# A change to a kernel

A Trainium2 kernel in Tile. Each change is traced through the code before it is run; then its result is given, and at the end why.

## The inputs

From the reference program:

~~~python
D_MODEL = 1024
BATCH = 1
SEQ = 1024
DEPTH = 2
EPS = 1e-6
GRID_W = 64
D_MIX = D_MODEL
HEAD_DIM = 64
ATT_HEADS = (D_MIX // 2) // HEAD_DIM
ATT_KV_HEADS = 2
ATT_GROUP = ATT_HEADS // ATT_KV_HEADS
ATT_WIDTH = ATT_HEADS * HEAD_DIM
KV_WIDTH = ATT_KV_HEADS * HEAD_DIM
ATT_SCALE = HEAD_DIM ** -0.5
Q_BLOCK = 128
ROPE_THETA = 10000.0
ROPE_AXIS_DIM = HEAD_DIM // 2
HGRN_WIDTH = D_MIX // 4
HGRN_DK = 64
HGRN_DV = 64
HGRN_HEADS = HGRN_WIDTH // HGRN_DV
HGRN_CHUNK = 16
CONV_WIDTH = D_MIX - ATT_WIDTH - HGRN_WIDTH
CONV_KERNEL = 31
CONV_PAD = (CONV_KERNEL - 1) // 2
D_FF = 4 * D_MODEL
IN_COLS = ATT_WIDTH + 2 * KV_WIDTH + 5 * HGRN_WIDTH + 2 * CONV_WIDTH
kernel_name = "hybrid_parallel_heads_encoder"
_drawn_inputs = setup_inputs
def setup_inputs(seed: int = 0) -> dict:
    key = jax.random.key(seed)
    ks = jax.random.split(key, 16)
    n = lambda k, shape: jax.random.normal(k, shape, jnp.float32)
    return {
        "x": n(ks[0], (BATCH, SEQ, D_MODEL)),
        "w_in": n(ks[1], (DEPTH, D_MODEL, IN_COLS)) * D_MODEL ** -0.5,
        "w_out": n(ks[2], (DEPTH, D_MIX, D_MODEL)) * D_MIX ** -0.5,
        "norm_mix": 1.0 + 0.05 * n(ks[3], (DEPTH, D_MODEL)),
        "norm_mlp": 1.0 + 0.05 * n(ks[4], (DEPTH, D_MODEL)),
        "q_norm": 1.0 + 0.05 * n(ks[5], (DEPTH, HEAD_DIM)),
        "k_norm": 1.0 + 0.05 * n(ks[6], (DEPTH, HEAD_DIM)),
        "hgrn_lb_fwd": 0.5 * n(ks[7], (DEPTH, HGRN_WIDTH)),
        "hgrn_lb_bwd": 0.5 * n(ks[8], (DEPTH, HGRN_WIDTH)),
        "hgrn_norm": 1.0 + 0.05 * n(ks[9], (DEPTH, HGRN_WIDTH)),
        "conv_w": n(ks[10], (DEPTH, CONV_KERNEL, CONV_WIDTH)) * CONV_KERNEL ** -0.5,
        "conv_b": 0.02 * n(ks[11], (DEPTH, CONV_WIDTH)),
        "conv_ln_g": 1.0 + 0.05 * n(ks[12], (DEPTH, CONV_WIDTH)),
        "conv_ln_b": 0.02 * n(ks[13], (DEPTH, CONV_WIDTH)),
        "w_mlp_in": n(ks[14], (DEPTH, D_MODEL, D_FF)) * D_MODEL ** -0.5,
        "w_mlp_out": n(ks[15], (DEPTH, D_FF, D_MODEL)) * D_FF ** -0.5,
    }
def setup_inputs(seed=0):
    import zlib
    import numpy as np
    out = dict(_drawn_inputs(seed))
    spreads = {}
    factors = {'q_norm': 8.0, 'k_norm': 8.0, 'hgrn_norm': 2.9, 'conv_b': 3.613, 'conv_ln_b': 7.071}
    for name, (base, spread) in spreads.items():
        noise = np.random.default_rng([zlib.crc32(name.encode()), seed]).standard_normal(out[name].shape)
        drawn = base * np.exp(spread * noise) if base else spread * noise
        out[name] = __import__('jax').numpy.asarray(drawn.astype(out[name].dtype))
    for name, factor in factors.items():
        out[name] = (out[name] * factor).astype(out[name].dtype)
    return out
~~~

## The kernel

This version passes the check below. Parts that the changes do not touch are left out, as marked.

~~~python
from contextlib import ExitStack
import numpy as np
import concourse.bass as bass
import concourse.tile as tile
from concourse import mybir
from concourse._compat import with_exitstack
F32 = mybir.dt.float32
F32R = mybir.dt.float32r
I32 = mybir.dt.int32
U8 = mybir.dt.uint8
AF = mybir.ActivationFunctionType
ALU = mybir.AluOpType
AX = mybir.AxisListType
P = 128
L = 1024
DM = 1024
KT = DM // P
DFF = 4096
DEPTH = 2
ZT = 20
EPS = 1e-6
CK = 31
CPAD = 15
LEVELS = (2, 4, 8, 16, 32, 64)
NPAIR = DFF // P // 2
SG = 4
NAMES = ("M1", "M2", "M5", "M3", "M6", "M7", "M4")
ZORDER = (16, 18, 17, 19, 6, 10, 12, 14, 8, 5, 4, 0, 1, 2, 3, 7, 11, 13, 15, 9)
PAR = {}
_n = 0
for _name, _w in (
    ("nmix", 8), ("nmlp", 8), ("qn", 1), ("kn", 1), ("lbf", 2), ("lbb", 2), ("hn", 2),
    ("cw", 2 * CK), ("cb", 2), ("lg", 2), ("lb", 2),
):
    PAR[_name] = (_n, _w)
    _n += _w
NPAR = _n
@with_exitstack
def tile_hybrid_trunk(
    ctx: ExitStack,
    tc: tile.TileContext,
    xin: bass.AP,
# ... lines 43 to 51 left out
):
    nc = tc.nc
    cnt = [0]
    def nm(s):
        cnt[0] += 1
        return f"{s}_{cnt[0]}"
    class Pool:
        def __init__(self, name, side="left", space=None):
            self.st = ExitStack()
            kw = {} if space is None else {"space": space}
            if space is None:
                kw["side"] = side
            self.p = self.st.enter_context(tc.tile_pool(name=nm(name), bufs=1, **kw))
        def t(self, shape, tag, bufs=1, dt=F32):
            return self.p.tile(list(shape), dt, tag=tag, name=nm(tag), bufs=bufs)
        def close(self):
            self.st.close()
    dram = Pool("dram", space=bass.MemoryType.DRAM)
    psum = Pool("psum", space=bass.MemoryType.PSUM)
    cst = Pool("cst")
    wp = Pool("wp")
    sp_ = Pool("sp")
    for p in (dram, psum, cst, wp, sp_):
        ctx.callback(p.close)
    mixd = dram.t([4, P, L], "mixd")
    xd = dram.t([KT, P, L], "xd")
    qd = dram.t([4, P, L], "qd")
    kd = dram.t([P, L], "kd")
    gd = dram.t([2, P, L], "gd")
    xmd = dram.t([KT, P, L], "xmd")
    ad = dram.t([DFF // P // 2, 7, P, 512], "ad")
    def ps2():
        return psum.t([P, 2, 512], "S2", bufs=2)
    def psc():
        return psum.t([P, 512], "c", bufs=2)
    def pse():
        return psum.t([P, 512], "e", bufs=2)
    def tmp(shape=(P, L), dt=F32):
        return sp_.t(shape, "tmp", bufs=4, dt=dt)
    def x8(shape=(P, L), dt=F32):
        return sp_.t(shape, "x8", bufs=8, dt=dt)
    par = cst.t([P, DEPTH, NPAR], "par")
    cons = cst.t([P, 260], "cons")
    masks = cst.t([P, len(LEVELS), P], "masks", dt=U8)
    ident = cons[:, 0:128]
    hsel = cons[:, 128:130]
    ones = cons[:, 130:131]
    mean_w = cons[:, 131:132]
    same_head = cons[:, 132:260]
    def pv(l, name, i=0, w=1):
        o, n = PAR[name]
        return par[:, l, o + i : o + i + w]
    lbt = cst.t([P, DEPTH, 2, 2], "lbt")
    oml = cst.t([P, DEPTH, 2, 2], "oml")
    e_ = cst.t([P, DEPTH, 2, 2], "lbe")
    m_ = cst.t([P, 2, 2], "lbm")
    def lower_bounds():
# ... lines 109 to 112 left out
        for l in range(DEPTH):
            nc.vector.tensor_tensor(e_[:, l], lbv[l], m_, op=ALU.subtract)
        nc.scalar.activation(e_, e_, AF.Exp)
        nc.vector.tensor_tensor(m_, e_[:, 0], e_[:, 1], op=ALU.add)
        nc.vector.reciprocal(m_, m_)
        for l in range(DEPTH):
            nc.vector.tensor_tensor(e_[:, l], e_[:, l], m_, op=ALU.mult)
        nc.vector.tensor_tensor(lbt[:, 0], e_[:, 0], e_[:, 0], op=ALU.subtract)
        nc.vector.tensor_tensor(m_, e_[:, 0], e_[:, 1], op=ALU.add)
        nc.vector.tensor_tensor(lbt[:, 1], m_, e_[:, 0], op=ALU.subtract)
        nc.vector.tensor_scalar(oml, lbt, -1.0, 1.0, op0=ALU.mult, op1=ALU.add)
    def rstd(src, n, scale):
        a = cst.t([P, 16], "nwa", bufs=2)[:, :n]
        y = cst.t([P, 16], "nwy", bufs=3)[:, :n]
        t = cst.t([P, 16], "nwt", bufs=2)[:, :n]
        nc.vector.tensor_scalar(a, src, scale, EPS, op0=ALU.mult, op1=ALU.add)
        nc.vector.tensor_scalar(y.bitcast(I32), a.bitcast(I32), -0.5, 1597463007.0, op0=ALU.mult, op1=ALU.add)
        for _ in range(3):
            nc.vector.scalar_tensor_tensor(t, y, -0.5, y, op0=ALU.mult, op1=ALU.mult)
            nc.vector.tensor_tensor(t, t, a, op=ALU.mult)
            nc.vector.scalar_tensor_tensor(y, t, 1.5, y, op0=ALU.add, op1=ALU.mult)
        return y
    def tok_sums(dst, src, rhs):
        n = rhs.shape[1]
        for tt in range(8):
            nc.tensor.matmul(
                dst[:, tt * n : (tt + 1) * n], src[:, tt * P : (tt + 1) * P], rhs, start=True, stop=True
            )
    def widen(compact, heads):
        w = tmp((P, 8, heads, P // heads))
        nc.scalar.activation(
            w,
            compact.rearrange("p (a b) -> p a b", b=heads).unsqueeze(3).to_broadcast([P, 8, heads, P // heads]),
            AF.Copy,
        )
        return w.rearrange("p a b c -> p a (b c)")
    def flip(w, half):
        b = pse()
        for q in range(4):
            nc.tensor.transpose(b[:, q * P : (q + 1) * P], w[:, half * 4 + q], ident)
        return b
# ... lines 154 to 157 left out
    def wnext(ahead=2):
        wahead(ahead + 1)
        return wready.pop(0)
    def wahead(n):
        while wsrc and len(wready) < n:
            wready.append(wtile(*wsrc.pop(0)))
    def wtile(src, eng):
        raw = wp.t([P, 1024], "raw", bufs=2)
        nc.sync.dma_start(raw, src)
        hi = wp.t([P, 1024], "whi", bufs=3, dt=F32R)
        lo = wp.t([P, 1024], "wlo", bufs=3, dt=F32R)
        nc.scalar.activation(hi, raw, AF.Copy)
        eng.tensor_tensor(lo, raw, hi.bitcast(F32), op=ALU.subtract)
        return hi, lo
    def split(x, hi, lo, g=None, eng=nc.vector):
        if g is None:
            nc.scalar.activation(hi, x, AF.Copy)
            eng.tensor_tensor(lo, x, hi.bitcast(F32), op=ALU.subtract)
        else:
            nc.scalar.activation(hi, x, AF.Copy, scale=g)
            nc.vector.scalar_tensor_tensor(lo, x, g, hi.bitcast(F32), op0=ALU.mult, op1=ALU.subtract)
    def dense(*a):
        drain(dense_steps(*a))
    def dense_steps(zp, whi, wlo, xs, order=range(KT)):
        order = list(order)
        for k in order:
# ... lines 184 to 193 left out
    def norm_stats(ssq):
        sp = pse()
        tok_sums(sp, ssq, ones)
        rc = cst.t([P, 8], "Rc", bufs=2)
        nc.vector.tensor_copy(rc, rstd(sp[:, 0:8], 8, 1.0 / DM))
        w = widen(rc, 1)
        rb = sp_.t([P, L], "Rb")
        for h in range(2):
            nc.scalar.activation(rb[:, h * 512 : (h + 1) * 512], flip(w, h), AF.Copy)
        return rc, rb
    class Norm:
        def __init__(self, gain, ssq=None):
            self.xs, self.gain, self.order, self.sums = [None] * KT, gain, [], 0
            self.ssq = tmp() if ssq is None else ssq
        def add(self, k, x, sq=True):
            xh = xsp.t([P, L], "xs", bufs=16, dt=F32R)
            xl = xsp.t([P, L], "xs", bufs=16, dt=F32R)
            split(x, xh, xl, self.gain(k))
            self.xs[k] = (xh, xl)
            self.order.append(k)
            if sq:
                self.square(x)
        def square(self, x, eng=nc.gpsimd):
            if self.sums == 0:
                nc.scalar.activation(self.ssq, x, AF.Square)
            else:
                sq = tmp()
                nc.scalar.activation(sq, x, AF.Square)
                eng.tensor_tensor(self.ssq, self.ssq, sq, op=ALU.add)
            self.sums += 1
        def done(self):
            self.rc, self.rb = norm_stats(self.ssq)
            return self.rc, self.rb
        def sum_rows(self):
            all_ones = tmp((P, P))
            nc.gpsimd.memset(all_ones, 1.0)
            for half in halves(self.ssq):
                s = pse()
                nc.tensor.matmul(s, all_ones, half, start=True, stop=True)
                nc.scalar.activation(half, s, AF.Copy)
            return self.ssq
    def halves(t):
        return t[:, 0:512], t[:, 512:1024]
    def drain(gen):
        for _ in gen:
            pass
# ... lines 240 to 247 left out
        norm.add(k, xk[k], sq=False)
# ... lines 249 to 251 left out
    for l in range(DEPTH):
        src_d = xin if l == 0 else xd
        xs = norm.xs
        hg = Pool("hg", side="right")
        zcols = list(ZORDER)
        def norm_now(got=[]):
            if not got:
                got.append(norm.done())
            return got[0]
        def zsteps(col, then):
            assert zcols.pop(0) == col
            whi, wlo = wnext()
            if col == ZORDER[2]:
                zp = [psc(), psc()]
            else:
                zp = ps2()
            yield from dense_steps(zp, whi, wlo, xs, norm.order)
            then(zp if type(zp) is list else zp.rearrange("p a b -> p (a b)"))
            yield
        def ztile(col):
            got = []
            drain(zsteps(col, got.append))
            return got[0]
        def evac(zp, dst):
            rb = norm_now()[1]
            if type(zp) is list:
                for o, z, b in zip(halves(dst), zp, halves(rb)):
                    nc.vector.tensor_tensor(o, z, b, op=ALU.mult)
            else:
                nc.vector.tensor_tensor(dst, zp, rb, op=ALU.mult)
# ... lines 282 to 313 left out
        def conv_all():
            yield from conv(0)
            yield from conv(1)
            yield from conv_tail(ys)
# ... lines 318 to 353 left out
        class Hgrn:
            def __init__(self, ls, mid=lambda: None):
                self.ls = ls
                X = self.X = hg.t([P, 4, L], "X")
                T = self.T = hg.t([P, 2, L], "T")
# ... lines 359 to 424 left out
            def scores(self, lev):
                X = self.X
# ... lines 427 to 457 left out
            def core(self):
# ... lines 459 to 491 left out
                for d in range(2):
                    U = pse()
# ... lines 494 to 564 left out
        def rope(x):
            sh = tmp()
            nc.vector.stream_shuffle(sh, x, swap)
            nc.gpsimd.tensor_tensor(x, x, ropeC, op=ALU.mult)
            nc.vector.tensor_tensor(sh, sh, ropeS, op=ALU.mult)
            nc.vector.tensor_tensor(x, x, sh, op=ALU.add)
        VS = []
        def vpart(zp):
            v = tmp()
            evac(zp, v)
            yield
            VS[:] = [x8((P, 8, P), dt=F32R) for _ in range(2)]
            for hf in range(2):
# ... lines 578 to 582 left out
                for g in range(2):
# ... lines 584 to 588 left out
                    )
        def kpart(zp):
            kz = tmp()
            evac(zp, kz)
# ... lines 593 to 606 left out
        nqc = cst.t([P, 4, 16], "nqc")
        def qpart(zp, j):
            qz = tmp()
            sq = tmp()
# ... lines 611 to 626 left out
        def qkv():
            rest = []
            def start(part):
                rest.append(part)
                next(part)
            for col, part in [(5, vpart), (4, kpart)] + [(j, lambda zp, j=j: qpart(zp, j)) for j in range(4)]:
                for k, _ in enumerate(zsteps(col, lambda zp: start(part(zp)))):
                    if k == 2 and rest:
                        drain(rest.pop(0))
                    yield
            drain(rest.pop(0))
# ... lines 638 to 644 left out
        KH, KL = [], []
        def keys(g):
            kk = tmp()
            nc.sync.dma_start(kk[0:64], kd[64 * g : 64 * g + 64])
            nc.sync.dma_start(kk[64:128], kd[64 * g : 64 * g + 64])
            kh = x8(dt=F32R)
            kl = x8(dt=F32R)
            split(kk, kh, kl)
            KH.append(kh)
            KL.append(kl)
        units = [(h, half, qt) for h in range(8) for half in range(2) for qt in range(4)]
        QSs, Ps, PTs, mrs = {}, {}, {}, {}
        def att_query(hf):
# ... lines 658 to 664 left out
            QS = ap_.t([P, 512], "QS", bufs=2, dt=F32R) if QS is None else QS.bitcast(F32R)
# ... lines 666 to 669 left out
        def att_scores(u):
            h, half, qt = units[u]
            j, hh, g = h // 2, h % 2, h // 4
            S = ps2()
            qs = QSs[u // 4][:, qt * P : (qt + 1) * P]
            for kk, first in ((KH[g], True), (KL[g], False)):
                for hb in range(2):
                    nc.tensor.matmul(
                        S[:, hb, :], qs, kk[:, hb * 512 : (hb + 1) * 512], start=first, stop=not first
                    )
            mx = cst.t([P, 4], "mx", bufs=4)
            ci = (half * 4 + qt) * 2 + hh
            if u == 0:
                Pt = x8((P, 2, 512))
            elif u == 1:
                Pt = hg.t([P, 2, 512], "m4", bufs=5)
            else:
                Pt = ap_.t([P, 2, 512], "P", bufs=3)
            nc.vector.tensor_scalar(
                Pt, S, nqc[:, j, ci : ci + 1], 3.0e38, op0=ALU.mult, op1=ALU.min, accum_out=mx[:, 1:2]
            )
            nc.scalar.activation(Pt, Pt, AF.Exp, bias=mx[:, 1:2], scale=-1.0, accum_out=mx[:, 2:3])
            nc.vector.reciprocal(mx[:, 3:4], mx[:, 2:3])
            nc.gpsimd.tensor_scalar(Pt, Pt, mx[:, 3:4], 0.0, op0=ALU.mult, op1=ALU.add)
            Ps[u] = Pt
        att_query(0)
# ... lines 696 to 698 left out
        drain(cg)
        xsp.close()
        ap_ = Pool("att")
        keys(1)
        def att_flip(u, hb):
# ... lines 704 to 709 left out
            for q in range(4):
                nc.tensor.transpose(t[:, q * P : (q + 1) * P], Pt[:, hb, q * P : (q + 1) * P], ident)
            hi = ph[:, :, (u % 2) * P : (u % 2 + 1) * P]
            lo = pl[:, :, (u % 2) * P : (u % 2 + 1) * P]
            src = t.rearrange("p (a b) -> p a b", a=4)
            nc.scalar.activation(hi, src, AF.Copy)
            nc.vector.tensor_tensor(lo, src, hi.bitcast(F32), op=ALU.subtract)
        PVs = {}
        def att_values(pr, hb):
            h, half, _ = units[pr * 2]
            j, hh, g = h // 2, h % 2, h // 4
            if j not in mrs:
                mrs[j] = x8()
            if pr % 2 == 0 and hb == 0:
                PVs[0] = pse()
            pvp = PVs[0]
            cs = slice((pr % 2) * 256, (pr % 2) * 256 + 256)
            n = 0
            for kb in range(4):
                for pt in PTs[(pr, hb)]:
                    nc.tensor.matmul(
                        pvp[:, cs], VS[g][:, hb * 4 + kb, :], pt[:, kb, :],
                        start=hb == 0 and n == 0, stop=hb == 1 and n == 7,
                    )
                    n += 1
            if pr % 2 == 1 and hb == 1:
                rows = slice(64 * hh, 64 * hh + 64)
                ot = tmp((P, 2, 512))
                nc.scalar.activation(ot[rows, 0], pvp[64:128], AF.Copy)
                nc.scalar.activation(ot[rows, 1], pvp[0:64], AF.Copy)
                nc.gpsimd.tensor_tensor(
                    mrs[j][rows, half * 512 : half * 512 + 512], ot[rows, 0], ot[rows, 1], op=ALU.add
                )
        mixs = [None] * KT
        def mix_split(k, raw, pool, tag, bufs, eng=nc.vector):
            mh = pool.t([P, L], tag, bufs=bufs, dt=F32R)
            ml = pool.t([P, L], tag, bufs=bufs, dt=F32R)
            split(raw, mh, ml, eng=eng)
            mixs[k] = (mh, ml)
        NU = len(units)
        mxp = None
        todo = [6, 7, 4, 5]
        for u in range(NU):
            if u % 4 == 0 and u + 4 < NU:
                att_query(u // 4 + 1)
            if u + 2 < NU:
# ... lines 756 to 759 left out
            att_flip(u, 1)
            if gen is not None and u % 2 == 0:
                try:
                    next(gen)
                except StopIteration:
                    gen = None
                    hg.close()
                    mxp = Pool("mx", side="right")
            if mxp is not None:
                if todo:
                    k = todo.pop(0)
                    mr = tmp()
                    nc.sync.dma_start(mr, mixd[(k - 4) % 4])
                    mix_split(k, mr, mxp, "mx", 14)
                for j in (0, 1):
                    if u >= 16 * j + 18 and mixs[j] is None:
                        mix_split(j, mrs[j], mxp, "mx", 14)
        att_values(NU // 2 - 1, 0)
        att_values(NU // 2 - 1, 1)
        ap_.close()
        xsp = Pool("xs")
        mix_split(2, mrs[2], mxp, "mx", 14)
        mix_split(3, mrs[3], xsp, "xs", 16)
        xT = []
        norm = Norm(lambda k: None, sp_.t([P, L], "Rb"))
        for j in range(KT):
            xt = tmp()
            nc.sync.dma_start(xt, src_d[j])
            whi, wlo = wnext(min(2, KT - 1 - j))
            zp = ps2()
            dense(zp, whi, wlo, mixs, (6, 7, 4, 5, 0, 1, 2, 3))
            nc.vector.tensor_tensor(xt, xt, zp.rearrange("p a b -> p (a b)"), op=ALU.add)
            nc.sync.dma_start(xmd[j], xt)
            if j < KT - 1:
                norm.square(xt)
            xT.append(x8())
            nc.scalar.activation(xT[j], xt, AF.Copy, scale=pv(l, "nmlp", j))
        mxp.close()
        mtp = Pool("mt", side="right")
        xs = norm.xs
        last_l = l == DEPTH - 1
        def m_t():
            return mtp.t([P, L], "m", bufs=14)
        def b_t():
            return xsp.t([P, L], "xs", bufs=16)
        def ordered(e, i):
            if chain is not None:
                if e in chain:
                    tc.add_manual_dep(i.ins, chain[e].name, mybir.DependencyInfo(
                        mybir.DependencyClass.NoSync, mybir.DependencyReason.DATA), reason="order")
                chain[e] = i.ins
        def parts(src, box):
            hi, lo = halves(box.bitcast(F32R))
            if type(src) is tuple:
                s = tmp((P, 512))
                ordered("p", nc.gpsimd.tensor_tensor(s, *src, op=ALU.add))
                src = s
            ordered("a", nc.scalar.activation(hi, src, AF.Copy))
            ordered("v", nc.vector.tensor_tensor(lo, src, hi.bitcast(F32), op=ALU.subtract))
            return hi, lo
        chain = {}
        def add(dst, a, b):
            nc.gpsimd.tensor_tensor(dst, a, b, op=ALU.add)
        def sub(dst, a, b):
            ordered("p", nc.gpsimd.tensor_tensor(dst, a, b, op=ALU.subtract))
        PASSES = ((0, 0), (0, 1), (1, 0))
        def store_half(p, name, t):
            nc.sync.dma_start(ad[p, NAMES.index(name)], t)
        PASSES = ((0, 0), (0, 1), (1, 0))
        def store_halves(p, names, t):
            for n, h in zip(names, halves(t)):
                nc.sync.dma_start(ad[p, NAMES.index(n)], h)
        def side(p, o, c, d):
            (b11, b12), (b21, b22) = halves(o[0]), halves(o[1])
            (t1, t2), (t3, t4) = halves(c), halves(d)
            nc.sync.dma_start(ad[p, NAMES.index("M1")], b11)
            store_halves(p, ("M2", "M3"), o[1])
            nc.gpsimd.tensor_tensor(t1, b12, b11, op=ALU.subtract)
            nc.gpsimd.tensor_tensor(t2, b22, t1, op=ALU.subtract)
            store_halves(p, ("M5", "M6"), c)
            nc.gpsimd.tensor_tensor(t4, b21, t2, op=ALU.subtract)
            nc.gpsimd.tensor_tensor(t3, b22, b12, op=ALU.subtract)
            store_halves(p, ("M7", "M4"), d)
        R4 = range(4)
        def unit(kh, n, kt):
            return xT[4 * kh + kt][:, n * 512 : (n + 1) * 512]
        BC, B = {}, {}
        def x_parts(name):
            if name == "M1":
                B[1] = [unit(0, 0, kt) for kt in R4]
                BC[name] = [parts(B[1][kt], b_t()) for kt in R4]
                B[2] = [unit(0, 1, kt) for kt in R4]
            elif name == "M2":
                B[3] = [unit(1, 0, kt) for kt in R4]
                BC[name] = [parts(B[3][kt], b_t()) for kt in R4]
                B[4] = [unit(1, 1, kt) for kt in R4]
            elif name == "M5":
                BC[name] = []
                for kt in R4:
                    nc.vector.tensor_tensor(B[1][kt], B[2][kt], B[1][kt], op=ALU.subtract)
                    BC[name].append(parts(B[1][kt], b_t()))
            elif name == "M3":
                BC[name] = [parts(B[4][kt], m_t()) for kt in R4]
            elif name == "M6":
                for kt in R4:
                    sub(B[2][kt], B[4][kt], B[2][kt])
                    nc.vector.tensor_tensor(B[4][kt], B[4][kt], B[1][kt], op=ALU.subtract)
                BC[name] = [parts(B[4][kt], m_t()) for kt in R4]
            elif name == "M4":
                for kt in R4:
                    sub(B[3][kt], B[3][kt], B[4][kt])
                BC[name] = [parts(B[3][kt], m_t()) for kt in R4]
            else:
                BC[name] = [parts(B[2][kt], m_t() if kt < 2 else b_t()) for kt in R4]
        def w_split(name, a11, a12, a21, a22, box):
            if name == "M3":
                sub(a12, a12, a11)
            src = {"M1": a11, "M2": a12, "M5": (a21, a22), "M6": a11, "M3": a12, "M4": a22, "M7": a21}[name]
            both = parts(src, box)
            if name == "M5":
                sub(a21, a11, a21)
                sub(a11, a22, a21)
            return both
        wflip = [0]
        def w_box():
            wflip[0] += 1
            return wp.t([P, 1024], "whi" if wflip[0] % 2 else "wlo", bufs=3)
        raws, WC = {}, {}
        def load_pair(p):
            raws[p] = []
            for i in range(2):
                t = wp.t([P, 1024], "raw", bufs=2) if p % 2 == 0 else b_t()
                nc.sync.dma_start(t, w1[l, 2 * p + i])
                raws[p].append(t)
        def spare(p, first=False):
            return tmp() if p % 2 == 0 or p == 1 and first else x8()
        def w_parts(p, name):
            (a11, a12), (a21, a22) = halves(raws[p][0]), halves(raws[p][1])
            WC[p, name] = w_split(name, a11, a12, a21, a22, w_box())
        st = {}
        def scaled(eng, dst, src, h):
            eng.tensor_tensor(dst, src, r2[:, h * 512 : (h + 1) * 512], op=ALU.mult)
        def product(p, name):
            d = st.setdefault(p, {})
            if name in ("M1", "M5"):
                d["P" if name == "M1" else "R"] = psc() if name == "M1" else pse()
            elif name == "M2":
                d["Q"], d["S"] = (lambda t: (t[:, 0, :], t[:, 1, :]))(ps2())
            bank = d[{"M1": "P", "M6": "P", "M7": "P", "M2": "Q", "M4": "S", "M5": "R", "M3": "R"}[name]]
            w = WC.pop((p, name))
            n = 0
            for kt in R4:
                for i, j in PASSES:
                    nc.tensor.matmul(
                        bank, w[i][:, kt * P : (kt + 1) * P], BC[name][kt][j],
                        start=n == 0 and name not in ("M6", "M7", "M3"), stop=n == 11,
                        skip_group_check=True,
                    )
                    n += 1
            def join(m, h, a, b):
                o = d["o"][m][:, h * 512 : (h + 1) * 512]
                nc.vector.tensor_tensor(o, a, b, op=ALU.add)
                nc.scalar.activation(o, o, AF.Relu)
                nc.scalar.activation(o, o, AF.Square)
                if p >= NPAIR - SG:
                    scaled(nc.vector, o, o, h)
                return o
            if name == "M1":
                d["m1"], d["r5"] = halves(spare(p, True))
                nc.scalar.activation(d["m1"], bank, AF.Copy)
            elif name == "M2":
                d["o"] = [spare(p), spare(p)]
                store_half(p, "M1", join(0, 0, bank, d["m1"]))
            elif name == "M5":
                nc.scalar.activation(d["r5"], bank, AF.Copy)
            elif name == "M3":
                nc.scalar.activation(d["m1"], bank, AF.Copy)
            elif name == "M6":
                b11, b12 = halves(d["o"][0])
                join(0, 1, bank, d["m1"])
                d["t"] = halves(x8()) + halves(x8())
                nc.vector.tensor_tensor(d["t"][0], b12, b11, op=ALU.subtract)
                store_half(p, "M5", d["t"][0])
            elif name == "M7":
                t1, t2, t3, t4 = d["t"]
                nc.scalar.activation(d["m1"], bank, AF.Copy)
                b12, b22 = d["o"][0][:, 512:1024], join(1, 1, bank, d["r5"])
                b21 = join(1, 0, d["S"], d["m1"])
                store_half(p, "M3", b22)
                store_half(p, "M2", b21)
                nc.vector.tensor_tensor(t2, b22, t1, op=ALU.subtract)
                nc.gpsimd.tensor_tensor(t3, b22, b12, op=ALU.subtract)
                nc.gpsimd.tensor_tensor(t4, b21, t2, op=ALU.subtract)
                for n, t in (("M6", t2), ("M7", t3), ("M4", t4)):
                    store_half(p, n, t)
        ORDER = ("M1", "M5", "M2", "M3", "M6", "M4", "M7")
        seq = [(p, n) for n in ORDER for p in range(2)] + [(p, n) for p in range(2, NPAIR) for n in ORDER]
        WT, AS, CB = {}, {}, {}
        def load2(sg, i):
            for q in range(SG):
                t = m_t() if i == 1 else x8() if sg > 0 else b_t() if q > 1 else wp.t([P, 1024], "raw", bufs=2)
                nc.sync.dma_start(t, w2[l, 2 * (sg * SG + q) + i])
                WT[q, i] = t
        def load_a(sg, name):
            for h in range(2):
                t = b_t() if sg == 0 and name == "M1" else m_t()
                q = sg * SG + 2 * h
                nc.sync.dma_start(
                    t.rearrange("p (q t) -> p q t", q=2),
                    ad[q : q + 2, NAMES.index(name)].rearrange("q p t -> p q t"),
                )
                yield from halves(t)
        NG = NPAIR // SG
        def parts2(sg, name, q):
            if q == 0 and sg > 0 and name in ("M1", "M2"):
                load2(sg, 0 if name == "M1" else 1)
            if q == 0:
                for n in (name, NAMES[(NAMES.index(name) + 1) % 7]):
                    g = sg + (n == "M1" and name == "M4")
                    if (g, n) not in AS and g < NG:
                        AS[g, n] = list(load_a(g, n))
            a11, a21 = halves(WT[q, 0])
            if name != "M1":
                a12, a22 = halves(WT[q, 1])
            else:
                a12, a22 = None, None
            if q < 2 or q == 2 and (name not in ("M2", "M7") or sg == NG - 1):
                boxes = b_t(), b_t()
            elif q == 2:
                boxes = tmp(), tmp()
            else:
                boxes = wp.t([P, 1024], "whi", bufs=3), wp.t([P, 1024], "wlo", bufs=3)
            CB[sg, name, q] = (
                w_split(name, a11, a12, a21, a22, boxes[0]), parts(AS[sg, name][q], boxes[1])
            )
        AHEAD = 4
        nload, nsplit = 0, 0
        for k, (p, name) in enumerate(seq):
            while nload < NPAIR and nload <= max(1, p + 1):
                load_pair(nload)
                nload += 1
            while nsplit < len(seq) and nsplit <= k + AHEAD:
                if seq[nsplit][1] not in BC:
                    x_parts(seq[nsplit][1])
                w_parts(*seq[nsplit])
                nsplit += 1
            product(p, name)
            if k == 14 - AHEAD:
                chain = None
            if k == 1:
                norm.square(xt)
            if k == 18:
                r2 = norm.sum_rows()
            if 40 <= k < 48:
                sl = r2[:, (k - 40) * P : (k - 39) * P]
                nc.vector.tensor_scalar(sl, sl, 1.0 / DM, EPS, op0=ALU.mult, op1=ALU.add)
                nc.vector.reciprocal(sl, sl)
            if k == len(seq) - 10:
                load2(0, 0)
                AS[0, "M1"] = list(load_a(0, "M1"))
            if k == len(seq) - 4:
                chain = {}
                for q in R4:
                    parts2(0, "M1", q)
            if k == len(seq) - 3:
                load2(0, 1)
        if not last_l:
            norm = Norm(lambda k: pv(l + 1, "nmix", k))
        acc = {}
        def quad(m, h, dt):
            return acc[m, dt][:, h * 512 : (h + 1) * 512]
        def residual(m, h):
            for i in range(2):
                t = m_t()
                k = 4 * m + 2 * i
                nc.sync.dma_start(
                    t.rearrange("p (q t) -> p q t", q=2),
                    xmd[k : k + 2, :, h * 512 : (h + 1) * 512].rearrange("q p t -> p q t"),
                )
                yield from halves(t)
        stages = [(sg, n) for sg in range(DFF // P // 2 // SG) for n in NAMES]
        bank = {}
        TARGET = {
            "M1": ((0, 0),), "M2": ((0, 0),), "M6": ((0, 1),), "M4": ((1, 0),), "M7": ((1, 0), (1, 1)),
            "M5": ((1, 1),), "M3": ((0, 1),),
        }
        LAST = {"M2": (0, 0), "M6": (0, 1), "M7": (1, 1), "M4": (1, 0)}
        FETCH = {"M1": (0, 0), "M3": (0, 1), "M6": (1, 1), "M7": (1, 0)}
        nparts, seen, res = 4, set(), {}
        for k, (sg, name) in enumerate(stages):
            final = sg == stages[-1][0]
            if sg == NG - 2 and name in FETCH:
                res[FETCH[name]] = list(residual(*FETCH[name]))
            if name == "M1":
                two = [ps2(), ps2()]
                bank["P"] = [two[dt % 2][:, dt // 2, :] for dt in R4]
            elif name in ("M2", "M4", "M5"):
                bank["Q"] = [psc() if dt % 2 else pse() for dt in R4]
            banks = bank["P" if name in ("M1", "M6", "M7") else "Q"]
            if final and name == "M4":
                wahead(2)
            for dt in R4:
                while nparts < min(4 * len(stages), 4 * k + dt + 8):
                    parts2(*stages[nparts // 4], nparts % 4)
                    nparts += 1
                n = 0
                for q in range(SG):
                    w, a = CB[sg, name, q]
                    for i, j in PASSES:
                        nc.tensor.matmul(
                            banks[dt], w[i][:, dt * P : (dt + 1) * P], a[j],
                            start=n == 0 and name not in ("M6", "M7", "M3"), stop=n == 3 * SG - 1,
                            skip_group_check=True,
                        )
                        n += 1
                for m, h in TARGET[name]:
                    if (m, dt) not in acc:
                        acc[m, dt] = x8() if m == 0 else m_t()
                    sl, src = quad(m, h, dt), banks[dt]
                    if (m, h, dt) not in seen:
                        seen.add((m, h, dt))
                        nc.scalar.activation(sl, src, AF.Copy)
                        continue
                    with tc.high_priority():
                        nc.vector.tensor_tensor(sl, sl, src, op=ALU.add)
                    if sg == NG - 2 and LAST.get(name) == (m, h):
                        scaled(nc.gpsimd, sl, sl, h)
                        add(sl, sl, res[m, h][dt])
                if final and last_l and name == "M7":
                    nc.sync.dma_start(out[4 + dt, :, 512:1024], quad(1, 1, dt))
                if final and name in ("M6", "M4"):
                    j = dt + (4 if name == "M4" else 0)
                    if last_l:
                        cols = slice(0, 1024 if name == "M6" else 512)
                        nc.sync.dma_start(out[j, :, cols], acc[j // 4, dt][:, cols])
                    else:
                        norm.add(j, acc[j // 4, dt])
                        nc.sync.dma_start(xd[j], acc[j // 4, dt])
        mtp.close()
    xsp.close()
def host_layout(inputs):
    f = lambda n: np.asarray(inputs[n])
    c = np.ascontiguousarray
    x = c(f("x").reshape(L, DM).T).reshape(KT, P, L)
    w_in = c(f("w_in").reshape(DEPTH, KT, P, ZT, P).transpose(0, 3, 2, 1, 4)).reshape(DEPTH, ZT, P, DM)
    w_out = c(f("w_out").reshape(DEPTH, KT, P, KT, P).transpose(0, 3, 2, 1, 4)).reshape(DEPTH, KT, P, DM)
    w1 = c(f("w_mlp_in").reshape(DEPTH, KT, P, DFF // P, P).transpose(0, 3, 2, 1, 4)).reshape(DEPTH, DFF // P, P, DM)
    w2 = c(f("w_mlp_out").reshape(DEPTH, DFF // P, P, DM))
    par = np.zeros((P, DEPTH, NPAR), np.float32)
    def put(name, a):
        o, w = PAR[name]
        par[:, :, o : o + w] = a.reshape(P, DEPTH, w)
    tiles = lambda n, k: f(n).reshape(DEPTH, k, P).transpose(2, 0, 1)
    put("nmix", tiles("norm_mix", 8))
    put("nmlp", tiles("norm_mlp", 8))
    for n, s in (("qn", "q_norm"), ("kn", "k_norm")):
        put(n, np.concatenate([f(s), f(s)], axis=1).T)
    put("lbf", tiles("hgrn_lb_fwd", 2))
    put("lbb", tiles("hgrn_lb_bwd", 2))
    put("hn", tiles("hgrn_norm", 2))
    put("cw", f("conv_w").reshape(DEPTH, CK, 2, P).transpose(3, 0, 2, 1))
    put("cb", tiles("conv_b", 2))
    put("lg", tiles("conv_ln_g", 2))
    put("lb", tiles("conv_ln_b", 2))
    cons = np.zeros((P, 260), np.float32)
    cons[:, 0:128] = np.eye(P)
    cons[0:64, 128] = 1.0
    cons[64:128, 129] = 1.0
    cons[:, 130] = 1.0
    cons[:, 131] = 1.0 / 256
    cons[0:64, 132:196] = 1.0
    cons[64:128, 196:260] = 1.0
    inv = (np.float32(10000.0) ** (-np.arange(0, 32, 2, dtype=np.float32) / np.float32(32))).astype(np.float32)
    t = np.arange(L)
    rope = np.zeros((2, P, L), np.float32)
    for ax, pos in ((0, t // 64), (1, t % 64)):
        ang = (inv[:, None] * pos[None, :].astype(np.float32)).astype(np.float32)
        cs, sn = np.cos(ang.astype(np.float64)), np.sin(ang.astype(np.float64))
        for hd in range(2):
            b = hd * 64 + ax * 32
            rope[0, b : b + 16], rope[0, b + 16 : b + 32] = cs, cs
            rope[1, b : b + 16], rope[1, b + 16 : b + 32] = -sn, sn
    i = np.arange(P)
    masks = np.zeros((P, len(LEVELS), P), np.float32)
    for n, s in enumerate(LEVELS):
        same = (i[:, None] // (2 * s)) == (i[None, :] // (2 * s))
        diff = (i[:, None] // s) != (i[None, :] // s)
        masks[:, n] = same & diff
    return {
        "x_t": x, "w_in_t": w_in, "w_out_t": w_out, "w1_t": w1, "w2_t": w2,
        "par_t": par, "cons_t": cons, "rope_t": rope, "masks_t": masks,
    }
def kernel(**inputs):
    import concourse.bacc as _bacc
    from concourse.bass_utils import run_bass_kernel_spmd as _run
    nc = _bacc.Bacc("TRN2", target_bir_lowering=False, num_devices=1)
    arrays = host_layout(inputs)
    args = [
        nc.dram_tensor(n, a.shape, mybir.dt.from_np(a.dtype), kind="ExternalInput").ap()
        for n, a in arrays.items()
    ]
    o = nc.dram_tensor("out_t", (KT, P, L), F32, kind="ExternalOutput").ap()
    with tile.TileContext(nc) as tc:
        tile_hybrid_trunk(tc, *args, o)
    r = _run(nc, [arrays], core_ids=[0])
    got = np.asarray(r.results[0]["out_t"]).reshape(DM, L)
    return np.ascontiguousarray(got.T).reshape(1, L, DM)
~~~

## The check

Each version is built for the chip and then run in the instruction-level simulator with its race detector on. The run must end, and the outputs must be finite and agree with the reference within bounds. A version can fail by a data race, a semaphore race, a deadlock, NaN or inf, wrong values, a read of memory that it has not written, or a refusal by the build. The simulator fills memory that was never written with NaN and refuses most reads of bytes that still belong to an earlier tile. Tile gives a tile its slot at its first write; tiles of one tag take their slots in the order in which the code first writes them, while other ready work may be reordered; a deadlock over slots is found when the kernel is built.

## Change 1, to the kernel above

~~~diff
--- before.py
+++ after.py
@@ -1,4 +1,4 @@
-from contextlib import ExitStack
+from contextlib import ExitStack, nullcontext
 import numpy as np
 import concourse.bass as bass
 import concourse.tile as tile
@@ -24,7 +24,7 @@
 LEVELS = (2, 4, 8, 16, 32, 64)
 NPAIR = DFF // P // 2
 SG = 4
-NAMES = ("M1", "M2", "M5", "M3", "M6", "M7", "M4")
+NAMES = ("M1", "M2", "M5", "M6", "M3", "M7", "M4")
 ZORDER = (16, 18, 17, 19, 6, 10, 12, 14, 8, 5, 4, 0, 1, 2, 3, 7, 11, 13, 15, 9)
 PAR = {}
 _n = 0
@@ -783,19 +783,18 @@
         xT = []
         norm = Norm(lambda k: None, sp_.t([P, L], "Rb"))
         for j in range(KT):
-            xt = tmp()
+            xt = x8() if j < KT - 1 else tmp()
             nc.sync.dma_start(xt, src_d[j])
             whi, wlo = wnext(min(2, KT - 1 - j))
             zp = ps2()
             dense(zp, whi, wlo, mixs, (6, 7, 4, 5, 0, 1, 2, 3))
-            nc.vector.tensor_tensor(xt, xt, zp.rearrange("p a b -> p (a b)"), op=ALU.add)
-            nc.sync.dma_start(xmd[j], xt)
             if j < KT - 1:
+                nc.vector.tensor_tensor(xt, xt, zp.rearrange("p a b -> p (a b)"), op=ALU.add)
+                nc.sync.dma_start(xmd[j], xt)
                 norm.square(xt)
-            xT.append(x8())
-            nc.scalar.activation(xT[j], xt, AF.Copy, scale=pv(l, "nmlp", j))
-        mxp.close()
-        mtp = Pool("mt", side="right")
+                nc.scalar.activation(xt, xt, AF.Copy, scale=pv(l, "nmlp", j))
+                xT.append(xt)
+        xT.append(x8())
         xs = norm.xs
         last_l = l == DEPTH - 1
         def m_t():
@@ -822,24 +821,9 @@
             nc.gpsimd.tensor_tensor(dst, a, b, op=ALU.add)
         def sub(dst, a, b):
             ordered("p", nc.gpsimd.tensor_tensor(dst, a, b, op=ALU.subtract))
-        PASSES = ((0, 0), (0, 1), (1, 0))
         def store_half(p, name, t):
             nc.sync.dma_start(ad[p, NAMES.index(name)], t)
         PASSES = ((0, 0), (0, 1), (1, 0))
-        def store_halves(p, names, t):
-            for n, h in zip(names, halves(t)):
-                nc.sync.dma_start(ad[p, NAMES.index(n)], h)
-        def side(p, o, c, d):
-            (b11, b12), (b21, b22) = halves(o[0]), halves(o[1])
-            (t1, t2), (t3, t4) = halves(c), halves(d)
-            nc.sync.dma_start(ad[p, NAMES.index("M1")], b11)
-            store_halves(p, ("M2", "M3"), o[1])
-            nc.gpsimd.tensor_tensor(t1, b12, b11, op=ALU.subtract)
-            nc.gpsimd.tensor_tensor(t2, b22, t1, op=ALU.subtract)
-            store_halves(p, ("M5", "M6"), c)
-            nc.gpsimd.tensor_tensor(t4, b21, t2, op=ALU.subtract)
-            nc.gpsimd.tensor_tensor(t3, b22, b12, op=ALU.subtract)
-            store_halves(p, ("M7", "M4"), d)
         R4 = range(4)
         def unit(kh, n, kt):
             return xT[4 * kh + kt][:, n * 512 : (n + 1) * 512]
@@ -924,36 +908,38 @@
                 if p >= NPAIR - SG:
                     scaled(nc.vector, o, o, h)
                 return o
-            if name == "M1":
-                d["m1"], d["r5"] = halves(spare(p, True))
-                nc.scalar.activation(d["m1"], bank, AF.Copy)
-            elif name == "M2":
-                d["o"] = [spare(p), spare(p)]
-                store_half(p, "M1", join(0, 0, bank, d["m1"]))
-            elif name == "M5":
-                nc.scalar.activation(d["r5"], bank, AF.Copy)
-            elif name == "M3":
-                nc.scalar.activation(d["m1"], bank, AF.Copy)
-            elif name == "M6":
-                b11, b12 = halves(d["o"][0])
-                join(0, 1, bank, d["m1"])
-                d["t"] = halves(x8()) + halves(x8())
-                nc.vector.tensor_tensor(d["t"][0], b12, b11, op=ALU.subtract)
-                store_half(p, "M5", d["t"][0])
-            elif name == "M7":
-                t1, t2, t3, t4 = d["t"]
-                nc.scalar.activation(d["m1"], bank, AF.Copy)
-                b12, b22 = d["o"][0][:, 512:1024], join(1, 1, bank, d["r5"])
-                b21 = join(1, 0, d["S"], d["m1"])
-                store_half(p, "M3", b22)
-                store_half(p, "M2", b21)
-                nc.vector.tensor_tensor(t2, b22, t1, op=ALU.subtract)
-                nc.gpsimd.tensor_tensor(t3, b22, b12, op=ALU.subtract)
-                nc.gpsimd.tensor_tensor(t4, b21, t2, op=ALU.subtract)
-                for n, t in (("M6", t2), ("M7", t3), ("M4", t4)):
-                    store_half(p, n, t)
+            with tc.high_priority() if p == NPAIR - 1 else nullcontext():
+                if name == "M1":
+                    d["m1"], d["r5"] = halves(spare(p, True))
+                    nc.scalar.activation(d["m1"], bank, AF.Copy)
+                elif name == "M2":
+                    d["o"] = [spare(p), spare(p)]
+                    store_half(p, "M1", join(0, 0, bank, d["m1"]))
+                elif name == "M5":
+                    nc.scalar.activation(d["r5"], bank, AF.Copy)
+                elif name == "M3":
+                    nc.scalar.activation(d["m1"], bank, AF.Copy)
+                elif name == "M6":
+                    b11, b12 = halves(d["o"][0])
+                    join(0, 1, bank, d["m1"])
+                    d["t"] = halves(x8()) + halves(x8())
+                    nc.vector.tensor_tensor(d["t"][0], b12, b11, op=ALU.subtract)
+                    store_half(p, "M5", d["t"][0])
+                elif name == "M7":
+                    t1, t2, t3, t4 = d["t"]
+                    nc.scalar.activation(d["m1"], bank, AF.Copy)
+                    b12, b22 = d["o"][0][:, 512:1024], join(1, 1, bank, d["r5"])
+                    b21 = join(1, 0, d["S"], d["m1"])
+                    store_half(p, "M3", b22)
+                    store_half(p, "M2", b21)
+                    nc.vector.tensor_tensor(t2, b22, t1, op=ALU.subtract)
+                    nc.gpsimd.tensor_tensor(t3, b22, b12, op=ALU.subtract)
+                    nc.gpsimd.tensor_tensor(t4, b21, t2, op=ALU.subtract)
+                    for n, t in (("M6", t2), ("M7", t3), ("M4", t4)):
+                        store_half(p, n, t)
         ORDER = ("M1", "M5", "M2", "M3", "M6", "M4", "M7")
-        seq = [(p, n) for n in ORDER for p in range(2)] + [(p, n) for p in range(2, NPAIR) for n in ORDER]
+        seq = [(p, n) for n in ORDER[:5] for p in range(2)] + [(p, n) for p in range(2) for n in ORDER[5:]]
+        seq += [(p, n) for p in range(2, NPAIR) for n in ORDER]
         WT, AS, CB = {}, {}, {}
         def load2(sg, i):
             for q in range(SG):
@@ -962,7 +948,7 @@
                 WT[q, i] = t
         def load_a(sg, name):
             for h in range(2):
-                t = b_t() if sg == 0 and name == "M1" else m_t()
+                t = m_t() if sg > 0 or name not in ("M1", "M2") else b_t() if name == "M1" else tmp()
                 q = sg * SG + 2 * h
                 nc.sync.dma_start(
                     t.rearrange("p (q t) -> p q t", q=2),
@@ -983,7 +969,7 @@
                 a12, a22 = halves(WT[q, 1])
             else:
                 a12, a22 = None, None
-            if q < 2 or q == 2 and (name not in ("M2", "M7") or sg == NG - 1):
+            if q < 2 or q == 2 and (name not in ("M2", "M7") or sg in (0, NG - 1)):
                 boxes = b_t(), b_t()
             elif q == 2:
                 boxes = tmp(), tmp()
@@ -994,11 +980,20 @@
             )
         AHEAD = 4
         nload, nsplit = 0, 0
+        def last_tile():
+            ordered("v", nc.vector.tensor_tensor(xt, xt, zp.rearrange("p a b -> p (a b)"), op=ALU.add))
+            ordered("a", nc.scalar.activation(xT[7], xt, AF.Copy, scale=pv(l, "nmlp", 7)))
+            nc.sync.dma_start(xmd[7], xt)
+            mxp.close()
+            return Pool("mt", side="right")
+        mtp = None
         for k, (p, name) in enumerate(seq):
             while nload < NPAIR and nload <= max(1, p + 1):
                 load_pair(nload)
                 nload += 1
             while nsplit < len(seq) and nsplit <= k + AHEAD:
+                if nsplit == 4:
+                    mtp = last_tile()
                 if seq[nsplit][1] not in BC:
                     x_parts(seq[nsplit][1])
                 w_parts(*seq[nsplit])
@@ -1006,7 +1001,7 @@
             product(p, name)
             if k == 14 - AHEAD:
                 chain = None
-            if k == 1:
+            if k == 4:
                 norm.square(xt)
             if k == 18:
                 r2 = norm.sum_rows()
@@ -1023,6 +1018,7 @@
                     parts2(0, "M1", q)
             if k == len(seq) - 3:
                 load2(0, 1)
+                AS[0, "M2"] = list(load_a(0, "M2"))
         if not last_l:
             norm = Norm(lambda k: pv(l + 1, "nmix", k))
         acc = {}
@@ -1043,8 +1039,8 @@
             "M1": ((0, 0),), "M2": ((0, 0),), "M6": ((0, 1),), "M4": ((1, 0),), "M7": ((1, 0), (1, 1)),
             "M5": ((1, 1),), "M3": ((0, 1),),
         }
-        LAST = {"M2": (0, 0), "M6": (0, 1), "M7": (1, 1), "M4": (1, 0)}
-        FETCH = {"M1": (0, 0), "M3": (0, 1), "M6": (1, 1), "M7": (1, 0)}
+        LAST = {"M2": (0, 0), "M3": (0, 1), "M7": (1, 1), "M4": (1, 0)}
+        FETCH = {"M1": (0, 0), "M6": (0, 1), "M3": (1, 1), "M7": (1, 0)}
         nparts, seen, res = 4, set(), {}
         for k, (sg, name) in enumerate(stages):
             final = sg == stages[-1][0]
@@ -1052,26 +1048,13 @@
                 res[FETCH[name]] = list(residual(*FETCH[name]))
             if name == "M1":
                 two = [ps2(), ps2()]
-                bank["P"] = [two[dt % 2][:, dt // 2, :] for dt in R4]
+                bank["P"] = [two[dt // 2][:, dt % 2, :] for dt in R4]
             elif name in ("M2", "M4", "M5"):
                 bank["Q"] = [psc() if dt % 2 else pse() for dt in R4]
             banks = bank["P" if name in ("M1", "M6", "M7") else "Q"]
             if final and name == "M4":
                 wahead(2)
-            for dt in R4:
-                while nparts < min(4 * len(stages), 4 * k + dt + 8):
-                    parts2(*stages[nparts // 4], nparts % 4)
-                    nparts += 1
-                n = 0
-                for q in range(SG):
-                    w, a = CB[sg, name, q]
-                    for i, j in PASSES:
-                        nc.tensor.matmul(
-                            banks[dt], w[i][:, dt * P : (dt + 1) * P], a[j],
-                            start=n == 0 and name not in ("M6", "M7", "M3"), stop=n == 3 * SG - 1,
-                            skip_group_check=True,
-                        )
-                        n += 1
+            def collect(name, dt):
                 for m, h in TARGET[name]:
                     if (m, dt) not in acc:
                         acc[m, dt] = x8() if m == 0 else m_t()
@@ -1087,14 +1070,34 @@
                         add(sl, sl, res[m, h][dt])
                 if final and last_l and name == "M7":
                     nc.sync.dma_start(out[4 + dt, :, 512:1024], quad(1, 1, dt))
-                if final and name in ("M6", "M4"):
+                if final and name in ("M3", "M4"):
                     j = dt + (4 if name == "M4" else 0)
                     if last_l:
-                        cols = slice(0, 1024 if name == "M6" else 512)
+                        cols = slice(0, 1024 if name == "M3" else 512)
                         nc.sync.dma_start(out[j, :, cols], acc[j // 4, dt][:, cols])
                     else:
                         norm.add(j, acc[j // 4, dt])
                         nc.sync.dma_start(xd[j], acc[j // 4, dt])
+            for dt in R4:
+                while nparts < min(4 * len(stages), 4 * k + dt + 8):
+                    parts2(*stages[nparts // 4], nparts % 4)
+                    nparts += 1
+                n = 0
+                for q in range(SG):
+                    w, a = CB[sg, name, q]
+                    for i, j in PASSES:
+                        nc.tensor.matmul(
+                            banks[dt], w[i][:, dt * P : (dt + 1) * P], a[j],
+                            start=n == 0 and name not in ("M6", "M7", "M3"), stop=n == 3 * SG - 1,
+                            skip_group_check=True,
+                        )
+                        n += 1
+                if name in ("M1", "M6", "M7"):
+                    if dt % 2:
+                        collect(name, dt - 1)
+                        collect(name, dt)
+                else:
+                    collect(name, dt)
         mtp.close()
     xsp.close()
 def host_layout(inputs):
~~~

### Trace

1. The diff, in order.
- The import gains `nullcontext`. `NAMES` swaps M3 and M6, so `ad` indices and second-stage order change.
- In the w_out loop, `xt` becomes an `x8` tile for j<7 and a `tmp` tile for j=7. `xT` aliases `xt`, and `xT[7]` is a fresh `x8`.
- The j=7 add, store, scale, `mxp.close()` and the "mt" pool move into `last_tile`.
- `side` and `store_halves` go.
- The evacuations of `product` get a high-priority block for p=15.
- `seq` reorders M4/M7 of pairs 0 and 1.
- `load_a` puts (0,"M2") in `tmp`. The `parts2` box rule changes for sg 0.
- `norm.square(xt)` moves from k==1 to k==4.
- `LAST`, `FETCH`, the `bank["P"]` mapping and `collect` change.

2. Does swapping M3 and M6 break the in-place weight algebra? In `w_split`, M5 leaves `a21 = a11 - a21`, then `a11 = a22 - a21`. M6 only reads `a11`. M3 does `sub(a12, a12, a11)` and reads `a12`. Neither disturbs the other, and `ad` is stored and loaded through `NAMES.index`. The values agree.

3. Second-stage accumulation: M5 starts the Q banks, M6 adds to P, M3 adds to Q, M7 adds to P, and M4 starts new Q banks. No psc or pse tile is made between M5 and M3. Quad (0,1) receives M6 and then M3, so `LAST["M3"] = (0,1)`, the M3 store and `norm.add` match. `FETCH` loads (0,1) at M6, before its use at M3. `banks[dt]` in `two[dt // 2][:, dt % 2, :]` gives four distinct banks, and each pair is collected after both halves are multiplied. Correct.

4. `xT[7]` before its first read: at k=0 the split loop runs nsplit 0..4. seq[0..3] are M1, M1, M5, M5, which use `unit(0, ...)`, thus xT[0..3]. seq[4] is (0,M2), whose x_parts reads xT[4..7], and `if nsplit == 4: mtp = last_tile()` precedes it. `m_t` is first called for M3 (nsplit 6), when `mtp` exists. The `zp` of j=7 is read there, ahead of the `ps2()` of product (0,M2) at k=4. In `last_tile` the operands are the same as before. This closes.

5. Do x8 slots suffice for the w_out loop? Seven xt tiles plus xT[7] make 8 of 8. Older x8 tiles (`mrs`, keys, VS) have their last readers earlier in the code. xT[0..7] are released after x_parts of M4 (nsplit 10, at k=6) and M7 (nsplit 11, at k=7). Pair 1's `o[0]` (first written at k=5) can wait for them, because those x_parts need no x8 slot.

6. Now tag `tmp`, bufs=4, with `norm.square` at k==4. First writes in code order from j=7 on:
- X: `xt` of j=7 (DMA in).
- s0, s1: `parts` sums for M5 of pairs 0 and 1 (k=0), released after their split.
- A0: `d["m1"], d["r5"]` of pair 0, k=0 (`spare(0, True)`).
- A1: the same for pair 1, k=1; `p == 1 and first` makes it tmp.
- O0a: `d["o"][0]` of pair 0, written by `join(0, 0, bank, d["m1"])` at k=4, since seq[4] is (0,M2).
- sq: the tile in `square`, written after `product(p, name)` at k==4. Seven squares ran for j<7, so `self.sums` is 7 and the branch `sq = tmp()` is taken.
- Later: the s of (2,M5) at k=11, then O0b, `d["o"][1]` of pair 0, first written in M7 at k=11.

7. Which of X, A0, A1, O0a can be released before sq gets a slot?
- X: its last reader is `nc.scalar.activation(sq, x, AF.Square)`, the instruction that needs sq's slot.
- O0a: its half b12 is read by `nc.gpsimd.tensor_tensor(t3, b22, b12, ...)` in pair 0's M7, where b22 lies in O0b. O0b is a tmp first written after sq, so it queues behind sq.
- A0: r5 and the last m1 are read by the two joins in that same M7, which write O0b. Also behind sq.
- A1: its last readers are pair 1's M7 joins (k=13), which write O1b, an `x8` tile since `spare(1)` is x8. This is not tmp, so it needs its own check.

8. Can O1b be written without sq? x8 first writes after the xT tiles: O1a (k=5), the first t tile of pair 0 (k=8), that of pair 1 (k=9), the second t tile of pair 0 (t3, t4; k=11), then O1b (k=13). The second t tile of pair 0 is first written by `t3 = b22 - b12`, which reads O0b. Tiles of one tag are first written in code order, so O1b follows that tile, that tile follows O0b, O0b follows sq, and sq needs A1's slot. The ring is closed: sq → A1 → O1b → t3 tile → O0b → sq.

9. Could the scalar engine square X early, before O0a is written? The activation is ready long before M2's product, and readiness reorders other work, but not first writes within a tag; O0a precedes sq in the code. The earlier position, k==1, had X, A0, A1 and sq: exactly 4 after s0 and s1 left, and O0a came once X and sq were gone. The move adds O0a as a fifth live tile against 4 buffers. High priority applies only to p=15 and is no help here.

10. Remaining places. The chain edges of `last_tile` on "v" and "a" follow the preceding `parts` calls and precede later ones, forward only. `seq` runs M4 before M7 per pair, so `d["S"]` is written before `join(1, 0, d["S"], d["m1"])`. `load_a(0,"M2")` is reached at len-4 through `parts2(0,"M1",0)`, which also loads the next name, and again at len-3: a redundant second load into tmp, harmless to values. Pairs 0..3 were stored in `ad` long before. In `parts2`, q==2 boxes for sg 0 become `b_t`, within a rotating 16-buffer tag. The lines left out (`att_*`, `core` and others) do not decide the tmp count here, as their tiles precede X.

11. Weighing: the algebra, the PSUM groups and the `xT[7]` ordering hold. The decisive place is `if k == 4: norm.square(xt)`, which asks for a fifth tmp tile while X, A0, A1 and O0a each wait, directly or through x8 order, on that same square. It depends on no timing, given first writes in code order. The forecast is a slot deadlock found when the kernel is built.

Verdict before the run: it deadlocks (chance of passing: 10 in 100).

### Result

The version deadlocked.

~~~text
DeadlockException: Deadlock detected!
Tile tmp_1013_5783 (needed by I-5784, InstActivation from kernel.py::221) is waiting for a slot of tag 'tmp' of pool 'sp_5' (bufs=4); all of that tag's slots are held by tmp_1011_5777, tmp_963_5526, tmp_991_5669, tmp_996_5691.
Tile m_1303_8111 (needed by I-8112, InstDMACopy from kernel.py::947) is waiting for a slot of tag 'm' of pool 'mt_984' (bufs=14); all of that tag's slots are held by m_1000_5702, m_1005_5749, m_1006_5752, m_1007_5755, m_1008_5758, m_1018_5812, m_1019_5815, m_1020_5818, m_1021_5821, m_1023_5840, m_1024_5843, m_997_5693, m_998_5696, m_999_5699.
Tile raw_1060_6164 (needed by I-6165, InstDMACopy from kernel.py::876) is waiting for a slot of tag 'raw' of pool 'wp_4' (bufs=2); all of that tag's slots are held by raw_992_5671, raw_993_5673.
Tile xs_1078_6313 (needed by I-6314, InstDMACopy from kernel.py::876) is waiting for a slot of tag 'xs' of pool 'xs_919' (bufs=16); all of that tag's slots are held by xs_1025_5846, xs_1026_5849, xs_1039_6007, xs_1040_6009, xs_970_5586, xs_971_5589, xs_972_5592, xs_973_5595, xs_976_5605, xs_977_5609, xs_978_5613, xs_979_5617, xs_985_5641, xs_986_5644, xs_987_5647, xs_988_5650.
Tile c_1042_6014 (needed by I-6015, InstMatmult from kernel.py::897) is waiting for a slot of tag 'c' of pool 'psum_2' (bufs=2); all of that tag's slots are held by c_990_5656, c_995_5678.
Tile S2_1047_6049 (needed by I-6050, InstMatmult from kernel.py::897) is waiting for a slot of tag 'S2' of pool 'psum_2' (bufs=2); all of that tag's slots are held by S2_1010_5764, S2_1015_5789.
If the tiles on a line above must be live at the same time, raise bufs= for their tag or give some of them another tag.
  line 1165, in kernel: with tile.TileContext(nc) as tc:
~~~

## Trying a fix

Steps 6 to 9 found this: `tmp_1013_5783`, needed at line 221, is sq; the holders `tmp_963`, `tmp_991`, `tmp_996`, `tmp_1011` fit X, A0, A1, O0a. `if k == 4:` is the fault; sq must precede O0a. `k == 3` does that and keeps most of the delay.

~~~diff
--- before.py
+++ after.py
@@ -1002,5 +1002,5 @@
             if k == 14 - AHEAD:
                 chain = None
-            if k == 4:
+            if k == 3:
                 norm.square(xt)
             if k == 18:
~~~

At k == 3 the first writes run X, s0, s1, A0, A1, sq, O0a. Once s0 and s1 are split, sq is the fourth live tile; O0a waits only for X or sq, neither of which needs O0a. Later, O0b follows the short-lived sum of pair 2. `x8` tiles wait for `x_parts`, which needs none. The risk is a second fault in the reordered tail, such as the `tmp` loads of M2, but those counts fit four buffers. Chance of passing: 85 in 100.

The patched version passed the check.

The run confirms that with the square at `k == 3` the build finds no slot deadlock and the check passes; the patched version was not run on a chip. It cures the fault with one changed line, gives up one step of the square's move from `k == 1` to `k == 4`, and adds no order beyond an earlier place among the first writes of `tmp`. No other printed place needs mending.

## Why change 1 failed

The deciding rule is the check's: tiles of one tag are first written in code order, so a tile that is ready cannot pass an earlier one that waits for a slot. In the passing kernel `if k == 1:` placed the square before M2 of pair 0, and that gave sq its slot ahead of O0a.

On a chip. The build stops while the instructions are being ordered, so no program exists and nothing reaches a chip.

The trace in hindsight. Steps 6 to 9 decided it and hold. The message lists no waiting `x8` tile, so the link in step 8 that pins pair 1's tile rests on the code's order of first writes, not on the message. The waits on `raw`, `xs`, `m`, `c` and `S2` are likely consequences, and none of them remained once the square was moved. Step 10's redundant second load of (0,"M2") also stands in the patched version, which passed.

To carry over. When a change moves a step that takes a slot of a shared tag, list that tag's first writes in code order and, at the new place, ask whether any held tile can be released without the moved step itself and without a tile queued behind it.
